# A change to a kernel

A Trainium2 kernel in raw Bass. Each change is traced through the code before it is run; then its result is given, and at the end why.

## The inputs

From the reference program:

~~~python
D_MODEL = 1024
BATCH = 1
SEQ = 1024
DEPTH = 2
GRID_W = 64
CTX_LEN = 256
N_MIXERS = 2
N_LAYERS_A = (DEPTH + 1) // 2
N_LAYERS_B = DEPTH // 2
N_MOD = 6
NA_HEADS = 16
NA_HEAD_DIM = D_MODEL // NA_HEADS
WIN_H = 8
WIN_W = 16
LRU_WIDTH = D_MODEL
LRU_BLOCKS = 4
LRU_BLOCK_W = LRU_WIDTH // LRU_BLOCKS
CONV_W = 4
LRU_C = 8.0
N_GROUPS = 4
EXPERTS_PER_GROUP = 8
N_EXPERTS = N_GROUPS * EXPERTS_PER_GROUP
TOP_K = 2
EXPERT_FF = 512
MOE_BLOCK = 128
EPS = 1e-6
kernel_name = "hybrid_na_rglru_hmoe_dit"
_drawn_inputs = setup_inputs
def setup_inputs(seed: int = 0) -> dict:
    key = jax.random.key(seed)
    ks = jax.random.split(key, 32)
    D = D_MODEL
    f32 = jnp.float32
    def nrm(k, shape, s):
        return jax.random.normal(k, shape, f32) * s
    u = jax.random.uniform(ks[17], (N_LAYERS_B, 2, LRU_WIDTH), f32, minval=0.9, maxval=0.999)
    return {
        "x": nrm(ks[0], (BATCH, SEQ, D), 1.0),
        "c": nrm(ks[1], (BATCH, D), 1.0),
        "ctx": nrm(ks[2], (BATCH, CTX_LEN, D), 1.0),
        "c_ctx": nrm(ks[3], (D,), 1.0),
        "ada_w": nrm(ks[4], (DEPTH, D, N_MOD * D), D ** -0.5),
        "ada_b": nrm(ks[5], (DEPTH, N_MOD * D), 0.02),
        "norm_g": 1.0 + nrm(ks[6], (DEPTH, 2, D), 0.02),
        "na_w_qkv": nrm(ks[7], (N_LAYERS_A, D, 3 * D), D ** -0.5),
        "na_b_qkv": nrm(ks[8], (N_LAYERS_A, 3 * D), 0.02),
        "na_rpb": nrm(ks[9], (N_LAYERS_A, NA_HEADS, 2 * WIN_H - 1, 2 * WIN_W - 1), 0.5),
        "na_w_o": nrm(ks[10], (N_LAYERS_A, D, D), D ** -0.5),
        "na_b_o": nrm(ks[11], (N_LAYERS_A, D), 0.02),
        "lru_w_in": nrm(ks[12], (N_LAYERS_B, D, 2 * LRU_WIDTH), D ** -0.5),
        "lru_b_in": nrm(ks[13], (N_LAYERS_B, 2 * LRU_WIDTH), 0.02),
        "lru_conv_w": nrm(ks[14], (N_LAYERS_B, CONV_W, LRU_WIDTH), CONV_W ** -0.5),
        "lru_conv_b": nrm(ks[15], (N_LAYERS_B, LRU_WIDTH), 0.02),
        "lru_w_gate": nrm(ks[16], (N_LAYERS_B, 2, 2, LRU_BLOCKS, LRU_BLOCK_W, LRU_BLOCK_W), LRU_BLOCK_W ** -0.5),
        "lru_b_gate": nrm(ks[18], (N_LAYERS_B, 2, 2, LRU_WIDTH), 0.02),
        "lru_lambda": jnp.log(u) - jnp.log1p(-u),
        "lru_w_o": nrm(ks[19], (N_LAYERS_B, LRU_WIDTH, D), LRU_WIDTH ** -0.5),
        "lru_b_o": nrm(ks[20], (N_LAYERS_B, D), 0.02),
        "moe_w_group": nrm(ks[21], (DEPTH, D, N_GROUPS), D ** -0.5),
        "moe_b_group": nrm(ks[22], (DEPTH, N_GROUPS), 0.01),
        "moe_w_expert": nrm(ks[23], (DEPTH, N_GROUPS, D, EXPERTS_PER_GROUP), D ** -0.5),
        "moe_b_expert": nrm(ks[24], (DEPTH, N_GROUPS, EXPERTS_PER_GROUP), 0.01),
        "moe_w1": nrm(ks[25], (DEPTH, N_EXPERTS, D, EXPERT_FF), D ** -0.5),
        "moe_w3": nrm(ks[26], (DEPTH, N_EXPERTS, D, EXPERT_FF), D ** -0.5),
        "moe_w2": nrm(ks[27], (DEPTH, N_EXPERTS, EXPERT_FF, D), EXPERT_FF ** -0.5),
        "final_g": 1.0 + nrm(ks[28], (D,), 0.02),
    }
def setup_inputs(seed=0):
    import zlib
    import numpy as np
    out = dict(_drawn_inputs(seed))
    spreads = {}
    factors = {'lru_b_gate': 6.827, 'lru_b_o': 4.926, 'moe_b_expert': 4.04, 'final_g': 2.714}
    for name, (base, spread) in spreads.items():
        noise = np.random.default_rng([zlib.crc32(name.encode()), seed]).standard_normal(out[name].shape)
        drawn = base * np.exp(spread * noise) if base else spread * noise
        out[name] = __import__('jax').numpy.asarray(drawn.astype(out[name].dtype))
    for name, factor in factors.items():
        out[name] = (out[name] * factor).astype(out[name].dtype)
    return out
~~~

## The kernel

This version passes the check below. Parts that the changes do not touch are left out, as marked.

~~~python
from contextlib import ExitStack
import numpy as np
import concourse.bass as bass
from concourse import mybir
F32 = mybir.dt.float32
F32R = mybir.dt.float32r
I32 = mybir.dt.int32
ALU = mybir.AluOpType
ACT = mybir.ActivationFunctionType
AX = mybir.AxisListType.X
P = 128
D = 1024
KD = D // P
L = 1024
C = 256
N = L + C
NTL, NTC = L // P, C // P
NT = NTL + NTC
# ... lines 19 to 21 left out
HEADS, HD = 16, 64
PAIRS = HEADS // 2
WIN_H, WIN_W = 8, 16
GROUPS, EPG = 4, 8
EXPERTS = GROUPS * EPG
FF = 512
KF = FF // P
NR = GROUPS + EXPERTS
STRIP = 32
# ... lines 31 to 36 stand in the diff
MAGIC = 12582912.0
C_IOT = EPG
C_TOK = C_IOT + ITEMS
C_PERM = C_TOK + NT
C_K31 = C_PERM + EXPERTS
C_ALL = C_K31 + EXPERTS
NMOD = 6
EPS = 1e-6
# ... lines 45 to 59 left out
def row_to_all(ap_1d, n):
    return bass.AP(tensor=ap_1d.tensor, offset=ap_1d.offset, ap=[[0, P], [1, n]])
def expand(ap, *spots):
    dims = [list(d) for d in ap.ap]
    for place, size in spots:
        dims.insert(place, [0, size])
    return bass.AP(tensor=ap.tensor, offset=ap.offset, ap=dims)
def program(nc, A, out):
    root = ExitStack()
    with root:
        def sbuf(stack, name, shape, dt=F32):
            return stack.enter_context(nc.sbuf_tensor(name, shape, dt))
# ... lines 72 to 76 left out
        def gather_sem(name):
            return root.enter_context(nc.semaphore(name))
        def semaphores_anew():
            nums = sorted(s.num for s in taken)
            first = [n for n in nums if n - 1 not in nums]
            last = [n for n in nums if n + 1 not in nums]
# ... lines 83 to 94 left out
        PS = root.enter_context(nc.psum_tensor("PS", [P, 8, 512], F32))
        banks = lambda a, n: flat(PS[:, a:a + n, :])
        ident = sbuf(root, "ident", [P, P])
        ones = sbuf(root, "ones", [P, P])
        ltri = sbuf(root, "ltri", [P, P])
        epst = sbuf(root, "epst", [P, 1])
        cst, qcol = sbuf(root, "cst", [P, C_ALL]), sbuf(root, "qcol", [P, 1])
# ... lines 102 to 109 left out
        LOCAL = 3 * P
# ... lines 111 to 132 left out
        def modulation(hT, first, room):
            slab, qT, kT, VT, V, bq, mask, sl_in, w_ps, w_used, m_out, mo = first
            with ExitStack() as st:
# ... lines 136 to 161 left out
                with nc.Block() as block:
                    @block.sync
                    def _(sp):
# ... lines 165 to 183 left out
                    def _(g):
                        g.memset(ones[:, :], 1.0).then_inc(k_id, 1)
                        g.memset(epst[:, :], EPS).then_inc(k_id, 1)
                        g.memset(ident[:, :], 0.0).then_inc(k_id, 1)
                        g.wait_ge(k_id, 3)
                        g.affine_select(out=ident[:, :], in_=ident[:, :], compare_op=ALU.not_equal, fill=1.0,
                                        base=0, pattern=[[-1, P]], channel_multiplier=1).then_inc(k_done, 1)
                        g.affine_select(out=ltri[:, :], in_=ones[:, :], compare_op=ALU.is_gt, fill=0.0,
                                        base=0, pattern=[[1, P]], channel_multiplier=-1).then_inc(k_done, 1)
                        for q in range(4):
                            g.wait_ge(k_done, q + 2)
                            g.memset(qcol[32 * q:32 * q + 32, :], float(q)).then_inc(k_done, 1)
                        g.wait_ge(k_done, 6)
                        g.iota(csi[:, 0:EPG], pattern=[[-1, EPG]], base=EPG, channel_multiplier=0).then_inc(k_io, 1)
                        g.iota(csi[:, C_IOT:C_IOT + ITEMS], pattern=[[1, ITEMS]], base=0, channel_multiplier=0).then_inc(k_io, 1)
                        g.iota(csi[:, C_TOK:C_TOK + NT], pattern=[[P, NT]], base=0, channel_multiplier=1).then_inc(k_io, 1)
                        for o in range(2):
                            g.iota(csi[:, C_PERM + o:C_PERM + EXPERTS:2], pattern=[[-1 if o else 1, EPG], [2 * EPG, 2]],
                                   base=o * (2 * EPG - 1), channel_multiplier=0).then_inc(k_io, 1)
                        g.iota(csi[:, C_K31:C_ALL], pattern=[[-1, EXPERTS]], base=EXPERTS - 1, channel_multiplier=0).then_inc(k_io, 1)
# ... lines 204 to 226 left out
                    def _(a):
# ... lines 228 to 248 left out
                        a.sem_inc(w_used, 1)
# ... lines 250 to 273 left out
                    def _(v):
# ... lines 275 to 299 left out
                        v.tensor_copy(cst[:, :], csi[:, :]).then_inc(k_cst, 1)
# ... lines 301 to 330 left out
                        for g in range(NG):
# ... lines 332 to 335 left out
                            for j in range(QT):
                                q = slice(32 * j, 32 * j + 2)
                                v.tensor_tensor(mo[g % 2][q, :], PS[q, g % 2, :], ab[q, g % 2, :], ALU.add).then_inc(m_ready, 1)
# ... lines 339 to 352 left out
                    def _(t):
# ... lines 354 to 369 left out
                        def turn(n):
# ... lines 371 to 435 left out
        def attention(hT, OT, first):
            slab, qT0, kT0, VT, V0, bq, mask, sl_in, w_ps, w_used, m_out, mo = first
            with ExitStack() as st:
# ... lines 439 to 441 left out
                tab = [[sbuf(st, f"rpb_tab{b}{j}", [P, 2 * LOCAL]) for j in range(2)] for b in range(2)]
# ... lines 443 to 449 left out
                a_passed, v_passed, sp_passed = (sem(f"at_{x}_passed") for x in ("act", "dve", "sp"))
# ... lines 451 to 455 left out
                def whole(t, j):
                    (l0, nl), (c0, nc_) = place(t, j)
                    return l0, nl + nc_
# ... lines 459 to 464 left out
                with nc.Block() as block:
                    @block.sync
                    def _(sp):
                        def load_pair(h, first=False):
                            if not first:
                                for m, last_use in ((2, ("V", 4)), (1, ("K", 4)), (0, ("Q", 4))):
                                    sp.wait_ge(w_ps, NU * (h - 1) + USE[last_use] + 1)
                                    sp.sem_inc(sp_passed, 1)
                                    sp.dma_start(slab[m][:, :, :], slab_of(bass.ds(h, 1), m)).then_inc(sl_in[m], 16)
                            for j in range(2):
                                if not first:
                                    sp.wait_ge(bt_ok, 4 * (h - 1) + 2 * j + 2)
                                    sp.sem_inc(sp_passed, 1)
                                sp.dma_start(raw[j][:, :], A["rpb_t"][bass.ds(2 * h + j, 1)].rearrange("o p n -> (o p) n")
                                             ).then_inc(rb_in[j], 16)
                        def clear_slots(h):
                            n, rows = SLOTS // PAIRS, 74
                            dst = ys_d[bass.ds(h * n, n), :].rearrange("(i p) d -> p i d", p=rows)
                            sp.dma_start(dst, expand(zero[0:rows, :], (1, n // rows))).then_inc(cl_ok, 16)
# ... lines 484 to 491 left out
                    def _(g):
                        g.memset(zero[:, :], 0.0).then_inc(zr_ok, 1)
                        def table(h, hp, j, first):
# ... lines 495 to 497 left out
                            for w in range(2):
                                g.tensor_tensor(tab[hp][j][:, w * LOCAL:(w + 1) * LOCAL], mask[:, w, :], raw[j][:, :],
                                                ALU.subtract).then_inc(bt_ok, 1)
# ... lines 501 to 512 left out
                    def _(a):
                        a.sem_inc(oe_ok, 1)
                        def evac(h, hp, i):
# ... lines 516 to 519 left out
                            a.sem_inc(a_passed, 1)
# ... lines 521 to 536 left out
                        def pair(h, hp, last):
                            for t in range(NT):
# ... lines 539 to 550 left out
                                a.sem_inc(a_passed, 1)
# ... lines 552 to 558 left out
                    def _(v):
# ... lines 560 to 564 left out
                        def least(h, hp, t, link):
                            for j in range(2):
# ... lines 567 to 576 left out
                                v.sem_inc(v_passed, 1)
# ... lines 578 to 598 left out
                    def _(pe):
                        def scores(h, hp, t):
                            q = qT[hp][:, t * P:(t + 1) * P]
                            tiles = local_tiles(t)
                            for ctx in (True, False):
                                for j in range(2):
                                    rows = slice(j * HD, (j + 1) * HD)
# ... lines 606 to 665 left out
        def projection(l, nt, Z, w_o, b_o, RL):
            n_pairs = nt // 2
            with ExitStack() as st:
# ... lines 669 to 679 left out
                nm = lambda s: sem(f"{s}_p{l}")
                wo_in = [nm(f"wo_in{h}") for h in range(2)]
                wr_in, rows_in, rows_ok, bg_ok = nm("wr_in"), nm("rows"), nm("gain"), nm("bg")
# ... lines 683 to 687 left out
                with nc.Block() as block:
                    @block.sync
                    def _(sp):
# ... lines 691 to 694 left out
                        sp.dma_start(bo[:, :], row_to_all(b_o, D)).then_inc(rows_in, 16)
# ... lines 696 to 705 left out
                        sp.dma_start(rbias[:, GROUPS:NR], row_to_all(A["moe_b_expert"][l, 0, :], EXPERTS)).then_inc(wr_in, 16)
# ... lines 707 to 714 left out
                        if nt > NTL:
                            for j in range(2):
                                sp.wait_ge(x1_ok, NTL + j - 1)
                                load_x(j, A["ctx"][0, j * P:(j + 1) * P, :])
                    @block.gpsimd
                    def _(g):
# ... lines 721 to 731 left out
                    def _(v):
                        v.wait_ge(rows_in, 128)
# ... lines 734 to 738 left out
                        def tile(n, j, w, first=False):
# ... lines 740 to 749 left out
                            v.sem_inc(sum_ok, 1)
# ... lines 751 to 759 left out
                        def logits(n):
                            v.wait_ge(rt_ok, n + 1)
                            dst = RL[:, bass.ds(n, 1), :].rearrange("p o n -> p (o n)")
                            v.tensor_tensor(dst, PS[:, 6, 0:NR], rbias[:, :], ALU.add).then_inc(rl_ok, 1)
# ... lines 764 to 776 left out
                    def _(a):
                        def tile(n, j, rows, first=False):
                            a.wait_ge(x1_ok, n + 1)
                            a.dma_start(x1_d[rows, :], x1[j][:, :]).then_inc(x_out[j], 16)
# ... lines 781 to 785 left out
                            a.dma_start(h2_d[rows, :], hb[j][:, :]).then_inc(h_out[j], 16)
# ... lines 787 to 803 left out
                    def _(t):
                        def product(n):
                            if n >= 2:
                                t.wait_ge(x1_ok, n - 1)
                            for h in range(2):
                                if n == 0:
                                    t.wait_ge(wo_in[h], 16)
                                for k in range(KD):
                                    mm = t.matmul(PS[:, 2 * (n % 2) + h, :], Z[:, k, n * P:(n + 1) * P],
                                                  wo[:, k, h * 512:(h + 1) * 512], start=(k == 0), stop=(k == KD - 1))
                            mm.then_inc(op_ok, 1)
                        def route(n):
# ... lines 816 to 818 left out
                            for k in range(KD):
                                mm = t.matmul(PS[:, 6, 0:NR], ht[n % 2][:, k, :], wr[:, k, :], start=(k == 0), stop=(k == KD - 1))
# ... lines 821 to 824 left out
                            if n + 1 < nt:
                                product(n + 1)
                            if n:
                                route(n - 1)
                            transposes(t, n, n % 2, hb, h_ok, 4, ev_ok, tr_ok)
                        route(nt - 1)
        def moe(l, nt, RL, tabs, ng):
            dst, w01 = tabs
# ... lines 833 to 840 stand in the diff
                                      (("xT", QD), ("th", P), ("u", P), ("hid", P), ("hidT", P)))
                y = [sbuf(st, f"y_{l}{h}", [P, D]) for h in range(2)]
                carved, room = [0], flat(wt[WBUF - 1][:, :, :])
                def T(*shape):
                    n = int(np.prod(shape))
                    ap = room[:, carved[0]:carved[0] + n]
                    carved[0] += n
                    assert carved[0] <= NCH * CHUNK
                    names = "abcd"[:len(shape)]
                    return ap.rearrange(f"p ({' '.join(names)}) -> p {' '.join(names)}", **dict(zip(names, shape)))
                gl, el, m4 = T(nt, GROUPS), T(nt, GROUPS, EPG), T(nt, GROUPS)
                e8, m8, oh0, oh1 = T(nt, EPG), T(nt, EPG), T(nt, EPG), T(nt, EPG)
                gmax, gsum, best, v0, v1 = (T(nt) for _ in range(5))
                goh = T(nt, GROUPS)
# ... lines 855 to 869 stand in the diff
                g_in = [gather_sem(f"rows{j}_m{l}") for j in range(DEEP)]
                ib_ok, xT_ok, th_ok, u_ok, hid_ok, hT_ok, y_ok = (nm(x) for x in ("ib", "xT", "tanh", "u", "hid", "hidT", "y"))
                passed, a_passed, sp_passed = nm("passed"), nm("act_passed"), nm("sp_passed")
                io8, iot, tok = cst[:, 0:EPG], cst[:, C_IOT:C_IOT + ITEMS], cst[:, C_TOK:C_TOK + nt]
                perm, k31 = cst[:, C_PERM:C_PERM + EXPERTS], cst[:, C_K31:C_K31 + EXPERTS]
                w13v, w2v = A["w13"][l], A["w2s"][l]
                h2v = h2_d.rearrange("n (q c) -> (n q) c", q=4)
                UP, DOWN = 3, 4
                most = dict(min_val=1, max_val=ITEMS // ROUND)
                span = dict(min_val=2, max_val=ITEMS - 6)
                with nc.Block() as block:
                    @block.sync
                    def _(sp):
                        load_gate(sp, rows_in, l, 1)
                        if l == 1:
                            sp.dma_start(ng[:, :], row_to_all(A["final_g"], D)).then_inc(rows_in, 16)
                        else:
                            load_rows(sp, rows_in, l + 1, 0, A["norm_g"][l + 1, 0, :], ng[:, :])
                        def chunk(e, b, q):
                            view = w13v[bass.ds(e, 1), q] if q < 4 else w2v[bass.ds(e, 1), q - 4]
                            sp.dma_start(wt[b][:, q, :], view.rearrange("o p c -> (o p) c")).then_inc(w_in[b][q], 16)
                        def reload(r, b):
                            e = sp.value_load(ert[0:1, bass.ds(r, 1)], min_val=0, max_val=EXPERTS - 1)
                            over = sp.value_load(bnd[0:1, bass.ds(r - 2, 1)], **span)
                            for q in range(NCH):
                                sp.wait_ge(used[q], over + (1 if q == NCH - 1 else 0))
                                sp.sem_inc(sp_passed, 1)
                                chunk(e, b, q)
                        sp.wait_ge(tab_ok, 1)
                        for b in range(WBUF):
                            e = sp.value_load(ert[0:1, b:b + 1], min_val=0, max_val=EXPERTS - 1)
                            if b == WBUF - 1:
                                sp.wait_ge(idx_ok, 1)
                            for q in range(NCH):
                                chunk(e, b, q)
# ... lines 905 to 912 stand in the diff
                        g.wait_ge(idx_ok, 1)
                        count = g.value_load(npi[0:1, 0:1], **most)
                        def gather(n, j):
                            g.tensor_copy(ib[j][:, :], idx[:, bass.ds(n, 1)]).then_inc(ib_ok, 1)
                            g.wait_ge(ib_ok, n + 1)
                            g.sem_inc(passed, 1)
                            g.indirect_dma_start(out=xg[j][:, :], out_offset=None, in_=h2v,
                                                 in_offset=bass.IndirectOffsetOnAxis(ap=ib[j][:, :], axis=0)).then_inc(g_in[j], 16)
                        for j in range(DEEP):
                            gather(j, j)
                        with g.Fori(0, count) as i:
                            for j in range(ROUND):
                                g.wait_ge(xT_ok, ROUND * i + j + 1)
                                gather(ROUND * i + DEEP + j, j % DEEP)
# ... lines 927 to 929 left out
                    def _(a):
# ... lines 931 to 934 left out
                        a.wait_ge(tab_ok, 1)
                        count = a.value_load(npi[0:1, 0:1], **most)
                        a.sem_inc(y_ok, 1)
                        for h in range(2):
                            a.sem_inc(y_out[h], 16)
                        def tanh(n):
                            a.wait_ge(used[3], n + 1)
                            a.wait_ge(hid_ok, n + 1)
                            a.activation(th[:, :], PS[:, UP, 0:P], ACT.Tanh, scale=0.5).then_inc(th_ok, 1)
                        def result(n, j, buf):
                            a.wait_ge(used[5], n + 2)
                            for g in range(4):
                                ins = a.activation(buf[STRIP * j:STRIP * (j + 1), g * QD:(g + 1) * QD],
                                                   PS[32 * g:32 * g + 32, DOWN, 0:QD], ACT.Copy)
                            ins.then_inc(y_ok, 1)
                        tanh(0)
                        with a.Fori(0, count) as i:
                            for h in range(2):
                                for j in range(DEEP):
                                    n = ROUND * i + DEEP * h + j
# ... lines 955 to 959 left out
                                a.dma_start(ys_d[bass.ds((ROUND * i + DEEP * h) * STRIP, P), :], y[h][:, :]).then_inc(y_out[h], 16)
                        for h in range(2):
                            a.wait_ge(y_out[h], 16 * count + 16)
                        a.sem_inc(a_passed, 1)
                    @block.tensor
                    def _(t):
                        t.wait_ge(a_ok, 1)
                        w = (nt + 1) * EXPERTS
                        t.matmul(PS[:, 0, 0:w], ltri[:, :], flat(A2), start=True, stop=False)
                        for k in range(nt):
                            mm = t.matmul(PS[:, 0, (k + 1) * EXPERTS:w].rearrange("p (r e) -> p r e", e=EXPERTS), ones[:, :],
                                          expand(A2[:, k, :], (1, nt - k)), start=False, stop=(k == nt - 1))
                        mm.then_inc(cn_ok, 1)
                        e32 = slice(0, EXPERTS)
                        def spread(col):
# ... lines 975 to 984 stand in the diff
                                for g in range(4):
# ... lines 986 to 991 stand in the diff
                            t.wait_ge(hid_ok, n + 1)
                            for q in range(4):
                                if turn is not None:
                                    t.wait_ge(w_in[b][q], 16 * turn + 16)
                                for c in range(2):
                                    k = 2 * q + c
                                    for g in range(4):
                                        mm = t.matmul(PS[32 * g:32 * g + 32, UP, 0:QD], xT[:, k * 32:k * 32 + 32],
                                                      wt[b][:, q, c * 1024 + g * QD:c * 1024 + g * QD + QD],
                                                      start=(k == 0), stop=(k == KD - 1))
                                mm.then_inc(used[q], 1)
                        def down(n, b, turn=None):
                            t.wait_ge(hT_ok, n + 1)
                            t.wait_ge(y_ok, n + 1)
                            for q in range(4, 6):
                                if turn is not None:
                                    t.wait_ge(w_in[b][q], 16 * turn + 16)
                                for c in range(2):
                                    k = 2 * (q - 4) + c
                                    for g in range(4):
                                        mm = t.matmul(PS[32 * g:32 * g + 32, DOWN, 0:QD], hT[:, k * 32:k * 32 + 32],
                                                      wt[b][:, q, c * 1024 + g * QD:c * 1024 + g * QD + QD],
                                                      start=(k == 0), stop=(k == KF - 1))
# ... lines 1015 to 1045 stand in the diff
                    def _(v):
                        n_ = [0]
                        def link(ins):
                            n_[0] += 1
                            ins.then_inc(dv, 1)
                            v.wait_ge(dv, n_[0])
                        def first_best(val, mx, mask, hot, width):
                            link(v.tensor_reduce(mx, val, AX, ALU.max))
                            link(v.tensor_tensor(mask, val, expand(mx, (2, width)), ALU.is_equal))
                            link(v.tensor_tensor(mask, mask, expand(io8[:, 0:width], (1, nt)), ALU.mult))
                            link(v.tensor_reduce(best, mask, AX, ALU.max))
                            link(v.tensor_tensor(hot, mask, expand(best, (2, width)), ALU.is_equal))
                        def whole(x):
                            link(v.tensor_scalar(x, x, MAGIC, None, ALU.add))
                            link(v.tensor_scalar(x, x, MAGIC, None, ALU.subtract))
                        link(v.memset(one32, 1.0))
                        link(v.memset(bndf[:, 0:1], 0.0))
# ... lines 1063 to 1065 left out
                        v.tensor_tensor(gl, gl, expand(gmax, (2, GROUPS)), ALU.subtract).then_inc(d_ok, 1)
                        rle = RL[:, 0:nt, GROUPS:NR].rearrange("p t (g e) -> p t g e", g=GROUPS)
                        link(v.tensor_tensor(el, rle, expand(goh, (3, EPG)), ALU.mult))
# ... lines 1069 to 1073 left out
                        v.tensor_tensor(v1, v1, v0, ALU.subtract).then_inc(d_ok, 1)
                        for k, oh in enumerate((oh0, oh1)):
                            link(v.tensor_tensor(OH[:, k, :, :].rearrange("p t (g e) -> p t g e", g=GROUPS),
                                                 expand(goh, (3, EPG)), expand(oh, (2, GROUPS)), ALU.mult))
                        v.tensor_tensor(A2[:, 0:nt, :], OH[:, 0, :, :], OH[:, 1, :, :], ALU.add).then_inc(a_ok, 1)
                        v.wait_ge(e_ok, 2)
                        link(v.tensor_reduce(gsum, m4, AX, ALU.add))
                        link(v.tensor_scalar(v0, v1, 1.0, None, ALU.add))
                        link(v.tensor_tensor(v0, v0, gsum, ALU.mult))
                        link(v.reciprocal(w01[:, 0, :], v0))
                        link(v.tensor_tensor(w01[:, 1, :], w01[:, 0, :], v1, ALU.mult))
                        e32 = slice(0, EXPERTS)
# ... lines 1086 to 1097 stand in the diff
                        v.wait_ge(t_ok, 1)
# ... lines 1099 to 1112 stand in the diff
                        link(v.tensor_scalar(flat(itm), flat(df), 1.0 / STRIP, -31.0 / 64, ALU.mult, ALU.add))
                        whole(flat(itm))
                        link(v.scalar_tensor_tensor(out=flat(tin), in0=flat(itm), scalar=-float(STRIP), in1=flat(df),
                                                    op0=ALU.mult, op1=ALU.add))
                        link(v.tensor_tensor(OHt, expand(flat(tin), (2, STRIP)), expand(iot[:, 0:STRIP], (1, NA)), ALU.is_equal))
                        for k in range(2):
                            link(v.tensor_tensor(OHt[:, k * nt:k * nt + nt, :], OHt[:, k * nt:k * nt + nt, :],
# ... lines 1120 to 1128 stand in the diff
                        v.sem_inc(hid_ok, 1)
                        def rows_T(n, j, turn):
                            v.wait_ge(g_in[j], 16 * turn + 16)
                            v.transpose(xT[:, :], xg[j][:, :]).then_inc(xT_ok, 1)
                        def hidden(n):
                            v.wait_ge(th_ok, n + 1)
                            v.scalar_tensor_tensor(out=u[:, :], in0=th[:, :], scalar=1.0, in1=PS[:, UP, 0:P],
                                                   op0=ALU.add, op1=ALU.mult).then_inc(u_ok, 1)
                            v.wait_ge(u_ok, n + 1)
                            v.scalar_tensor_tensor(out=hid[:, :], in0=u[:, :], scalar=0.5, in1=PS[:, UP, P:2 * P],
                                                   op0=ALU.mult, op1=ALU.mult).then_inc(hid_ok, 1)
                            v.wait_ge(used[5], n + 1)
# ... lines 1141 to 1143 left out
                        with v.Fori(0, count) as i:
                            for j in range(ROUND):
                                n = ROUND * i + j
                                v.wait_ge(used[3], n + 1)
                                rows_T(n + 1, (j + 1) % DEEP, 2 * i + (j + 1) // DEEP)
                                hidden(n)
        def combine(l, nt, tabs, ng, hT):
            dst, w01 = tabs[0], tabs[1]
            last = hT is None
            with ExitStack() as st:
                bufs = lambda name, shape, dt=F32: [sbuf(st, f"{name}_c{l}{j}", shape, dt) for j in range(2)]
                ib, wb = bufs("ib", [P, 2], I32), bufs("wb", [P, 2])
# ... lines 1156 to 1158 left out
                nm = lambda s: sem(f"{s}_c{l}")
                x_in, x_out, h_out = ([nm(f"{s}{j}") for j in range(2)] for s in ("x_in", "x_out", "h_out"))
                y_in = [gather_sem(f"y_in{j}_c{l}") for j in range(2)]
                rows_ok, ib_ok, y_used, x2_ok = nm("gain"), nm("ib"), nm("y_used"), nm("x2")
                sum_ok, sqrt_ok, h_ok, tr_ok, ev_ok, dv, passed = (nm(s) for s in ("sum", "sqrt", "h", "tr", "ev", "dve", "passed"))
                norm_ok, rs_ok = nm("normed"), nm("rs")
                with nc.Block() as block:
                    @block.sync
                    def _(sp):
                        for j in range(2):
                            sp.dma_start(xt[j][:, :], x1_d[j * P:(j + 1) * P, :]).then_inc(x_in[j], 16)
                        with sp.Fori(1, nt // 2) as i:
                            for j in range(2):
                                sp.wait_ge(x2_ok, 2 * i + j - 1)
                                sp.dma_start(xt[j][:, :], x1_d[bass.ds((2 * i + j) * P, P), :]).then_inc(x_in[j], 16)
                    @block.gpsimd
                    def _(g):
                        def gather(n, j):
                            g.wait_ge(y_used, n + 1)
                            for k in range(2):
                                g.tensor_copy(ib[j][:, k:k + 1], dst[:, k, bass.ds(n, 1)]).then_inc(ib_ok, 1)
                            g.wait_ge(ib_ok, 2 * n + 2)
                            g.sem_inc(passed, 1)
# ... lines 1182 to 1189 left out
                    def _(v):
                        v.sem_inc(y_used, 2)
# ... lines 1192 to 1243 left out
                    def _(a):
# ... lines 1245 to 1259 left out
                        def store(n, j, rows):
                            if last:
                                a.wait_ge(h_ok, n + 1)
                                a.dma_start(out[0, rows, :], hb[j][:, :]).then_inc(h_out[j], 16)
# ... lines 1264 to 1273 left out
                        rows = lambda n: bass.ds(n * P, P)
# ... lines 1275 to 1290 left out
                        for j in range(2):
                            a.wait_ge(h_out[j] if last else x_out[j], 8 * nt)
                    if not last:
                        @block.tensor
                        def _(t):
                            t.sem_inc(ev_ok, 2)
# ... lines 1297 to 1301 left out
        def recurrent(hT, zT, yb):
# ... lines 1303 to 1306 left out
            with ExitStack() as st:
# ... lines 1308 to 1321 left out
                up_ok, pad_ok, u_ok = sem("up"), sem("pads"), sem("uT")
# ... lines 1323 to 1325 left out
                sp_passed = sem("lru_sp_passed")
# ... lines 1327 to 1332 left out
                with nc.Block() as block:
                    @block.sync
                    def _(sp):
# ... lines 1336 to 1341 left out
                        def load(b, first):
                            if not first:
                                sp.wait_ge(u_ps, 2 * b)
                                sp.sem_inc(sp_passed, 1)
                            sp.dma_start(wu[:, :, :], wiv[:, :, bass.ds(LW + b * LBW, LBW)]).then_inc(wu_in, 16)
                            if first:
                                params()
                            if not first:
                                sp.wait_ge(y_ps, 2 * b)
                                sp.sem_inc(sp_passed, 1)
                            sp.dma_start(wy[:, :, :], wiv[:, :, bass.ds(b * LBW, LBW)]).then_inc(wy_in, 16)
                            if not first:
                                sp.wait_ge(i_ps, 4 * b + 1)
                                sp.sem_inc(sp_passed, 1)
# ... lines 1356 to 1362 left out
                    def _(a):
                        for s in (tr_ok, ti_ok, y2_ok):
                            a.sem_inc(s, 1)
# ... lines 1366 to 1412 left out
                    def _(v):
# ... lines 1414 to 1437 left out
                        for o in range(2):
                            once(v.memset(UP[o][:, :], 0.0))
                            v.sem_inc(pad_ok, 1)
                        v.sem_inc(c_ok, 1)
                        v.sem_inc(z_ok, 1)
                        v.sem_inc(hd_ok, 1)
                        v.sem_inc(hd_ok, 1)
                        def conv(b, o, link):
# ... lines 1446 to 1459 left out
                            v.sem_inc(pad_ok, 1)
                            v.sem_inc(u_ok, 1)
# ... lines 1462 to 1477 left out
                        def scan(b, o, d, link):
# ... lines 1479 to 1483 left out
                            turn = back if d else (lambda ap: ap)
# ... lines 1485 to 1489 left out
                            v.sem_inc(hd_ok, 1)
# ... lines 1491 to 1511 left out
                    def _(t):
# ... lines 1513 to 1529 left out
                        t.sem_inc(i_ps, 1)
# ... lines 1531 to 1550 left out
        with ExitStack() as layer:
            RL = sbuf(layer, "RL0", [P, NT, NR])
            tabs = routing_tables(layer, 0, NT)
            with ExitStack() as att:
                hT = sbuf(att, "hT", [P, KD, N])
                OT = sbuf(att, "OT", [P, KD, N])
                with ExitStack() as heads:
                    first = first_pair(heads)
# ... lines 1559 to 1589 left out
def strips(w1, w3, w2):
    up = lambda w: np.asarray(w).reshape(2, EXPERTS, 4, 8, 32, 4, P).transpose(0, 1, 3, 2, 4, 5, 6)
# ... lines 1592 to 1612 left out
~~~

## The check

Each version is built for the chip and then run in the instruction-level simulator with its race detector on. The run must end, and the outputs must be finite and agree with the reference within bounds. A version can fail by a data race, a semaphore race, a deadlock, NaN or inf, wrong values, a read of memory that it has not written, or a refusal by the build. The simulator fills memory that was never written with NaN and refuses most reads of bytes that still belong to an earlier tile.

## Change 1, to the kernel above

~~~diff
--- before.py
+++ after.py
@@ -31,6 +31,8 @@
 ITEMS = 148
 DEEP = 4
 ROUND = 2 * DEEP
+QUAD = 4
+MORE = 40
 SLOTS = ITEMS * STRIP
 NCH, CHUNK, WBUF = 6, 2048, 3
 QD = D // 4
@@ -833,8 +835,9 @@
             NA = 2 * nt
             with ExitStack() as st:
                 wt = [sbuf(st, f"wt{l}{b}", [P, NCH, CHUNK]) for b in range(WBUF)]
-                idx, ert, bnd, npi = (sbuf(st, f"{x}_{l}", [P, w], I32) for x, w in
-                                      (("idx", ITEMS), ("ert", EXPERTS), ("bnd", EXPERTS + 1), ("npi", 1)))
+                idx, ert, bnd, npi, eo, over_o = (sbuf(st, f"{x}_{l}", [P, w], I32) for x, w in
+                                                  (("idx", ITEMS), ("ert", EXPERTS), ("bnd", EXPERTS + 1), ("npi", 3),
+                                                   ("eo", MORE), ("over", MORE)))
                 ib = [sbuf(st, f"ib_{l}{j}", [P, 1], I32) for j in range(DEEP)]
                 xg = [sbuf(st, f"xg_{l}{j}", [P, QD]) for j in range(DEEP)]
                 xT, th, u, hid, hT = (sbuf(st, f"{x}_{l}", [P, w]) for x, w in
@@ -855,15 +858,19 @@
                 OH, prod = T(2, nt, EXPERTS), T(2, nt, EXPERTS)
                 A2, prb = T(nt + 1, EXPERTS), T(nt, EXPERTS)
                 blk, key, base, one32, j32 = (T(EXPERTS) for _ in range(5))
-                kcol, bcol, pos, rank = (T(1) for _ in range(4))
+                kcol, bcol, pos, rank, scol, mcol, ovc, lo_c, hi_c = (T(1) for _ in range(9))
+                lim, delta, H2 = T(EXPERTS), T(EXPERTS), T(MORE)
+                late = T(nt, EXPERTS)
                 gt, Z, H = T(EXPERTS), T(EXPERTS), T(EXPERTS)
-                bndf, npf = T(EXPERTS + 1), T(1)
+                bndf, npf, overf = T(EXPERTS + 1), T(3), T(MORE)
                 df, itm, tin = T(2, nt), T(2, nt), T(2, nt)
                 OHt, OHi, idf = T(NA, STRIP), T(NA, ITEMS), T(ITEMS)
                 nm = lambda s: sem(f"{s}_m{l}")
                 dv, d_ok, e_ok, a_ok, cn_ok, z_ok, t_ok, g_ok, b_ok, o_ok, i_ok = (
                     nm(x) for x in ("dve", "diff", "exp", "assigned", "counts", "order", "tables", "later", "bases", "hot", "index"))
-                rows_in, tab_ok, idx_ok = nm("rows"), nm("tab"), nm("idx")
+                rows_in, tab_ok, idx_ok, h2_ok, eo_ok, tab2_ok = nm("rows"), nm("tab"), nm("idx"), nm("hot2"), nm("experts2"), nm("tab2")
+                single = (lambda r: r % QUAD == QUAD - 1) if nt > NTL else (lambda r: r % QUAD >= QUAD - 2)
+                few = sum(single(r) for r in range(EXPERTS))
                 w_in = [[nm(f"w{b}{q}") for q in range(NCH)] for b in range(WBUF)]
                 used = [nm(f"used{q}") for q in range(NCH)]
                 y_out = [nm(f"y_out{h}") for h in range(2)]
@@ -905,8 +912,17 @@
                         with sp.Fori(1, EXPERTS // WBUF) as i:
                             for b in range(WBUF):
                                 reload(WBUF * i + b, b)
-                        for r in range(EXPERTS // WBUF * WBUF, EXPERTS):
+                        for r in range(EXPERTS // WBUF * WBUF, EXPERTS - 1):
                             reload(r, r % WBUF)
+                        sp.wait_ge(tab2_ok, 1)
+                        rest = sp.value_load(npi[0:1, 1:2], min_val=1, max_val=MORE)
+                        with sp.Fori(0, rest) as i:
+                            e = sp.value_load(eo[0:1, bass.ds(i, 1)], min_val=0, max_val=EXPERTS - 1)
+                            over = sp.value_load(over_o[0:1, bass.ds(i, 1)], min_val=2, max_val=ITEMS)
+                            for q in range(NCH):
+                                sp.wait_ge(used[q], over + (1 if q == NCH - 1 else 0))
+                                sp.sem_inc(sp_passed, 1)
+                                chunk(e, (EXPERTS - 1) % WBUF, q)
                         sp.wait_ge(rows_in, 48 if l == 1 else 112)
                     @block.gpsimd
                     def _(g):
@@ -975,10 +991,14 @@
                             return expand(col[e32, 0], (1, P))
                         t.wait_ge(z_ok, 1)
                         t.matmul(PS[:, 1, 0:32], spread(cst[:, C_TOK:C_TOK + 1]), Z[e32, :], start=True, stop=True)
-                        t.matmul(PS[:, 1, 32:64], spread(bcol), Z[e32, :], start=True, stop=True)
-                        t.matmul(PS[:, 1, 64:96], spread(rank), ident[e32, e32], start=True, stop=True).then_inc(t_ok, 1)
+                        t.matmul(PS[:, 1, 32:64], spread(mcol), Z[e32, :], start=True, stop=True)
+                        t.matmul(PS[:, 1, 64:96], spread(rank), ident[e32, e32], start=True, stop=True)
+                        t.matmul(PS[:, 1, 192:193], spread(ovc), ones[e32, 0:1], start=True, stop=True)
+                        t.matmul(PS[:, 1, 128:160], spread(mcol), ident[e32, e32], start=True, stop=True)
+                        t.matmul(PS[:, 1, 160:192], spread(ovc), ltri[e32, e32], start=True, stop=True)
+                        t.matmul(PS[e32, 1, 193:194], ltri[e32, e32], ovc[e32, :], start=True, stop=True).then_inc(t_ok, 1)
                         t.wait_ge(g_ok, 1)
-                        t.matmul(PS[:, 1, 96:128], spread(bcol), H[e32, :], start=True, stop=True).then_inc(b_ok, 1)
+                        t.matmul(PS[:, 1, 96:128], spread(mcol), H[e32, :], start=True, stop=True).then_inc(b_ok, 1)
                         for k in range(2):
                             t.wait_ge(o_ok, k + 1)
                             for a_ in range(k * nt, k * nt + nt):
@@ -986,6 +1006,9 @@
                                     mm = t.matmul(PS[32 * g:32 * g + 32, 2, 0:ITEMS], OHt[:, a_, :], OHi[:, a_, :],
                                                   start=(a_ == 0), stop=(a_ == NA - 1))
                         mm.then_inc(i_ok, 1)
+                        t.wait_ge(h2_ok, 1)
+                        t.matmul(PS[:, 1, 256:256 + MORE], spread(cst[:, C_TOK:C_TOK + 1]), H2[e32, :],
+                                 start=True, stop=True).then_inc(eo_ok, 1)
                         t.sem_inc(used[5], 1)
                         def up(n, b, turn=None):
                             t.wait_ge(xT_ok, n + 1)
@@ -1015,31 +1038,34 @@
                                 mm.then_inc(used[q], 1)
                         def bound(r):
                             return t.value_load(bnd[0:1, bass.ds(r, 1)], **span)
-                        def expert(r, b, turn, lo, hi):
-                            first = turn if b < WBUF - 1 else turn + 1
-                            with t.Fori(lo + 1, hi) as n:
-                                up(n, b)
-                                down(n - 1, b, turn)
-                            up(hi, (b + 1) % WBUF, first)
-                            down(hi - 1, b)
+                        def expert(j, turn, lo, hi, last=False):
+                            b, nb = j % WBUF, (j + 1) % WBUF
+                            first = turn + 1 if nb == 0 else turn
+                            if not single(j):
+                                with t.Fori(lo + 1, hi) as n:
+                                    up(n, b)
+                                    down(n - 1, b, turn)
+                            if not last:
+                                up(hi, nb, first)
+                            down(hi - 1, b, turn if single(j) else None)
                         t.wait_ge(tab_ok, 1)
                         up(0, 0, 0)
-                        with t.Fori(0, EXPERTS // WBUF) as i:
-                            for b in range(WBUF):
-                                lo = t.value_load(bnd[0:1, bass.ds(WBUF * i + b, 1)], min_val=0, max_val=ITEMS - 6)
-                                expert(WBUF * i + b, b, i, lo, bound(WBUF * i + b + 1))
-                        R = EXPERTS // WBUF * WBUF
-                        for r in range(R, EXPERTS):
-                            lo, hi = bound(r), bound(r + 1)
-                            if r + 1 < EXPERTS:
-                                expert(r, r - R, EXPERTS // WBUF, lo, hi)
-                            else:
-                                with t.Fori(lo + 1, hi) as n:
-                                    up(n, r - R)
-                                    down(n - 1, r - R, EXPERTS // WBUF)
-                                down(hi - 1, r - R)
-                                t.wait_ge(used[3], hi)
-                                t.wait_ge(used[5], hi + 1)
+                        TURN = WBUF * QUAD
+                        with t.Fori(0, EXPERTS // TURN) as i:
+                            for j in range(TURN):
+                                lo = t.value_load(bnd[0:1, bass.ds(TURN * i + j, 1)], min_val=0, max_val=ITEMS - 6)
+                                expert(j, QUAD * i + j // WBUF, lo, bound(TURN * i + j + 1))
+                        for r in range(EXPERTS // TURN * TURN, EXPERTS - 1):
+                            expert(r, r // WBUF, bound(r), bound(r + 1), last=(r == EXPERTS - 2))
+                        t.wait_ge(tab2_ok, 1)
+                        rest = t.value_load(npi[0:1, 1:2], min_val=1, max_val=MORE)
+                        begin = t.value_load(bnd[0:1, EXPERTS - 1:EXPERTS], **span)
+                        with t.Fori(0, rest) as i:
+                            up(begin + i, (EXPERTS - 1) % WBUF, i + (EXPERTS - 1) // WBUF)
+                            down(begin + i, (EXPERTS - 1) % WBUF, i + (EXPERTS - 1) // WBUF)
+                        total = t.value_load(npi[0:1, 2:3], min_val=2, max_val=ITEMS)
+                        t.wait_ge(used[3], total)
+                        t.wait_ge(used[5], total + 1)
                         t.sem_inc(used[3], ROUND)
                         t.sem_inc(used[5], ROUND - 1)
                     @block.vector
@@ -1086,12 +1112,19 @@
                         v.wait_ge(cn_ok, 1)
                         link(v.tensor_scalar(blk, PS[:, 0, nt * EXPERTS:(nt + 1) * EXPERTS], 1.0 / STRIP, 31.0 / 64, ALU.mult, ALU.add))
                         whole(blk)
-                        link(v.tensor_scalar(blk, blk, 2.0, None, ALU.max))
                         link(v.scalar_tensor_tensor(out=key, in0=blk, scalar=float(EXPERTS), in1=k31, op0=ALU.mult, op1=ALU.add))
                         link(v.tensor_tensor_reduce(j32[e32, :], key[e32, :], ident[e32, e32], 1.0, 0.0, ALU.mult, ALU.add, kcol[e32, :]))
                         link(v.tensor_tensor_reduce(j32[e32, :], blk[e32, :], ident[e32, e32], 1.0, 0.0, ALU.mult, ALU.add, bcol[e32, :]))
                         link(v.tensor_scalar(gt[e32, :], key[e32, :], kcol[e32, :], None, ALU.is_gt))
                         link(v.tensor_reduce(pos[e32, :], gt[e32, :], AX, ALU.add))
+                        link(v.tensor_scalar(scol[e32, :], pos[e32, :], float(EXPERTS - few), None, ALU.is_ge))
+                        link(v.tensor_scalar(mcol[e32, :], bcol[e32, :], 2.0, -1.0, ALU.max, ALU.add))
+                        link(v.tensor_scalar(ovc[e32, :], bcol[e32, :], -1.0, 0.0, ALU.add, ALU.max))
+                        link(v.scalar_tensor_tensor(out=lo_c[e32, :], in0=scol[e32, :], scalar=-1.0, in1=mcol[e32, :],
+                                                    op0=ALU.mult, op1=ALU.mult))
+                        link(v.scalar_tensor_tensor(out=mcol[e32, :], in0=mcol[e32, :], scalar=1.0, in1=lo_c[e32, :],
+                                                    op0=ALU.add, op1=ALU.add))
+                        link(v.tensor_tensor(ovc[e32, :], ovc[e32, :], scol[e32, :], ALU.mult))
                         link(v.tensor_scalar(Z[e32, :], perm[e32, :], pos[e32, :], None, ALU.is_equal))
                         link(v.tensor_tensor_reduce(j32[e32, :], Z[e32, :], iot[e32, e32], 1.0, 0.0, ALU.mult, ALU.add, rank[e32, :]))
                         v.sem_inc(z_ok, 1)
@@ -1099,14 +1132,23 @@
                         link(v.tensor_copy(ert[:, :], PS[:, 1, 0:32]))
                         link(v.tensor_tensor_scan(bndf[:, 1:EXPERTS + 1], one32, PS[:, 1, 32:64], 0.0, ALU.mult, ALU.add))
                         link(v.tensor_copy(bnd[:, :], bndf))
-                        link(v.tensor_scalar(npf, bndf[:, EXPERTS:EXPERTS + 1], 1.0 / ROUND, 0.5 - 0.5 / ROUND, ALU.mult, ALU.add))
-                        whole(npf)
+                        link(v.tensor_scalar(npf[:, 1:2], PS[:, 1, 192:193], 1.0, None, ALU.add))
+                        link(v.tensor_tensor(npf[:, 2:3], bndf[:, EXPERTS:EXPERTS + 1], PS[:, 1, 192:193], ALU.add))
+                        link(v.tensor_scalar(npf[:, 0:1], npf[:, 2:3], 1.0 / ROUND, 0.5 - 0.5 / ROUND, ALU.mult, ALU.add))
+                        whole(npf[:, 0:1])
                         v.tensor_copy(npi[:, :], npf).then_inc(tab_ok, 1)
                         v.tensor_scalar(H[e32, :], PS[e32, 1, 64:96], rank[e32, :], None, ALU.is_gt).then_inc(g_ok, 1)
                         v.wait_ge(b_ok, 1)
                         link(v.tensor_scalar(base, PS[:, 1, 96:128], float(STRIP), None, ALU.mult))
-                        link(v.tensor_tensor(prb, PS[:, 0, 0:nt * EXPERTS].rearrange("p (t e) -> p t e", e=EXPERTS),
-                                             expand(base, (1, nt)), ALU.add))
+                        link(v.tensor_scalar(lim, PS[:, 1, 128:160], float(STRIP), None, ALU.mult))
+                        link(v.tensor_scalar(delta, PS[:, 1, 160:192], bndf[:, EXPERTS:EXPERTS + 1], float(STRIP), ALU.add, ALU.mult))
+                        link(v.tensor_tensor(delta, delta, lim, ALU.subtract))
+                        link(v.tensor_tensor(delta, delta, base, ALU.subtract))
+                        before = PS[:, 0, 0:nt * EXPERTS].rearrange("p (t e) -> p t e", e=EXPERTS)
+                        link(v.tensor_tensor(late, before, expand(lim, (1, nt)), ALU.is_ge))
+                        link(v.tensor_tensor(late, late, expand(delta, (1, nt)), ALU.mult))
+                        link(v.tensor_tensor(prb, before, expand(base, (1, nt)), ALU.add))
+                        link(v.tensor_tensor(prb, prb, late, ALU.add))
                         link(v.tensor_tensor(prod, OH, expand(prb, (1, 2)), ALU.mult))
                         link(v.tensor_reduce(df, prod, AX, ALU.add))
                         link(v.tensor_copy(flat(dst[:, :, :]), flat(df)))
@@ -1120,9 +1162,20 @@
                                                  expand(tok, (2, STRIP)), ALU.mult))
                             v.tensor_tensor(OHi[:, k * nt:k * nt + nt, :], expand(itm[:, k, :], (2, ITEMS)),
                                             expand(iot, (1, nt)), ALU.is_equal).then_inc(o_ok, 1)
+                        link(v.tensor_scalar(lo_c[e32, :], PS[e32, 1, 193:194], 1.0, None, ALU.add))
+                        link(v.tensor_tensor(hi_c[e32, :], lo_c[e32, :], ovc[e32, :], ALU.add))
+                        link(v.tensor_scalar(H2[e32, :], iot[e32, 0:MORE], lo_c[e32, :], None, ALU.is_ge))
+                        v.scalar_tensor_tensor(out=H2[e32, :], in0=iot[e32, 0:MORE], scalar=hi_c[e32, :], in1=H2[e32, :],
+                                               op0=ALU.is_lt, op1=ALU.mult).then_inc(h2_ok, 1)
+                        link(v.tensor_scalar(overf, iot[:, 0:MORE], bndf[:, EXPERTS:EXPERTS + 1], -1.0, ALU.add, ALU.add))
+                        link(v.tensor_copy(overf[:, 0:1], bndf[:, EXPERTS - WBUF:EXPERTS - WBUF + 1]))
+                        link(v.tensor_copy(over_o[:, :], overf))
                         v.wait_ge(i_ok, 1)
                         link(v.tensor_scalar(idf, PS[:, 2, 0:ITEMS], 4.0, qcol[:, :], ALU.mult, ALU.add))
                         v.tensor_copy(idx[:, :], idf).then_inc(idx_ok, 1)
+                        v.wait_ge(eo_ok, 1)
+                        link(v.tensor_copy(eo[:, :], PS[:, 1, 256:256 + MORE]))
+                        v.tensor_copy(eo[:, 0:1], ert[:, EXPERTS - 1:EXPERTS]).then_inc(tab2_ok, 1)
                         v.wait_ge(idx_ok, 1)
                         v.wait_ge(tab_ok, 1)
                         count = v.value_load(npi[0:1, 0:1], **most)
~~~

### Trace

1. The hunks in order.
- Constants: `QUAD = 4`, `MORE = 40`.
- SBUF: `npi` grows to 3 columns; `eo` and `over_o` of 40 int32 are new.
- Carved scratch: adds `scol, mcol, ovc, lo_c, hi_c`, `lim`, `delta`, `H2`, `late`, wider `npf`, `overf`. New semaphores `h2_ok`, `eo_ok`, `tab2_ok`; new `single` and `few`.
- Sync queue: expert 31 leaves `reload`; a loop of `rest` trips loads buffer 1 from `eo` and `over_o`.
- PE tables: `mcol` replaces `bcol`; new products in bank 1 at 128:160, 160:192, 192, 193, and 256:296 from `H2`.
- PE main loop: turns of 12 experts, singles without an inner loop, a closing loop of `rest` items.
- DVE: the split into main and overflow strips, late destinations, `H2`, `overf`, `eo`.

2. Space. With nt = 10 the carving runs: 810 floats through `goh`, 2090 after `prod`, 2762 after `prb`, 2922 after the five rows of 32, 2931 after nine columns. Then `lim` and `delta` reach 2995, `H2` occupies 2995..3034, `late` ends at 3355, `H` at 3451, `overf` at 3527, `tin` at 3587, and `idf` at 7335. The assertion allows 12288. The SBUF tensors grow by 328 bytes per partition, too little to settle by a sum here.

3. Does the static rule `single(r)` match the data's `scol`? The iotas give `perm` = 0, 15, 16, 31, 1, 14, 17, 30, and so on to 7, 8, 23, 24. Places with r % 4 == 3 hold positions 24..31, and r % 4 == 2 holds 16..23. Layer 0 has `few` = 8, so the threshold is 24; layer 1 has 16, so it is 16. Both match.

4. Strip counts. For an ordinary expert `mcol` = (max(b,2) - 1) + 1 + 0. For a single, (b' - 1) + 1 - (b' - 1) = 1. `ovc` = max(b - 1, 0) times `scol`. So bnd[1] ≥ 2, which meets the `span` minimum. Layer 1's 16 smallest experts own at most half of 2048 assignments: at most 32 + 16 strips, less 16 main ones where every expert is occupied, about 32. `MORE` of 40 holds that.

5. Destinations. `delta` = 32*(bndf[32] + earlier overflow) - lim - base, and a late token gets before + base + delta, which is the overflow start plus before - lim. `ltri` is nonzero for column > row, so the prefix at 160:192 is exclusive; the product at 193 gives the same per expert row. `H2` is 1 for prefix + 1 ≤ i < prefix + 1 + ovc, so `eo[i]` names the overflow expert and column 0 is then replaced by `ert[31]`. This agrees with the item order.

6. Operand rules. Each new DVE instruction has at most one PSUM tensor input, for example `npf[:, 2:3]` from `bndf` and PS 192. PSUM writes come from PE only, in fp32. The bank-1 products are each a whole group (`start=True, stop=True`), so clearing written-bits harms no partial sum; the Trainium skill's PSUM page says that clearing leaves the data.

7. Could PE's write to bank 1 at 256:296 meet a DVE read of bank 1? DVE's last earlier read is `lo_c` from PS 193, linked, before `.then_inc(h2_ok, 1)`. PE waits `h2_ok`. The next DVE read of bank 1 follows `v.wait_ge(eo_ok, 1)`. Between them DVE reads bank 2 after `i_ok`. This closes.

8. PE main loop. i = 0, j = 0: buffer 0, turn 0, next buffer 1, first = 0. j = 2: next buffer 0, first = 1. i = 1, j = 11: expert 23, buffer 2, turn 7, next turn 8. After the two turns come experts 24..30; expert 30 skips the next `up`. A single runs `up(hi)` then `down(hi - 1, b, turn)`, so its chunks 4 and 5 are waited for. An ordinary expert has at least one inner trip, which waits for them.

9. Closing loop. Expert 31 is turn 10 of buffer 1: PE waits 16*10 + 16, and SP's eleventh load into buffer 1 supplies it. `over_o[0]` = bnd[29], exactly the former r - 2. For i ≥ 1, `over_o[i]` = bnd[32] - 1 + i = begin + i, since expert 31 has one strip. SP thus reloads after item begin + i - 1, and PE's `up` and `down` of that item supply the counts, with `used[5]` offset by one. No cycle appears: `up(n)` needs hidden n - 1, and `down(n)` needs hidden n and result n - 1. The ACT loop's order is partly left out, but either order of `tanh(n + 1)` and `result(n)` admits this.

10. Table ownership. `npi` is written before `tab_ok`; `over_o` and `eo` before `tab2_ok`. SP and PE wait on both before reading. This closes.

11. Is every carved tile dead before its memory is reused? `room = flat(wt[WBUF - 1][:, :, :])` makes the scratch lie inside `wt[2]`. SP reloads that buffer behind:
`if b == WBUF - 1: sp.wait_ge(idx_ok, 1)`.
With CHUNK = 2048, `H2` at floats 2995..3034 lies in chunk q = 1 of `wt[2]`. For nt = 8 it is 330 + 324 = 654 for the first rows, then OH/prod 1024, A2/prb 544, 160, 9, 64: about 2450, also chunk 1.

12. Step 11's nt = 8 sum needs correcting. The first rows through `goh` are 32 + 256 + 32 + 256 + 40 + 32 = 648, so `H2` begins at 648 + 1024 + 544 + 160 + 9 + 64 = 2449. It is still in chunk 1.

13. Who reads `H2`, and when? PE, in
`t.matmul(PS[:, 1, 256:256 + MORE], spread(cst[:, C_TOK:C_TOK + 1]), H2[e32, :], ...).then_inc(eo_ok, 1)`,
issued after `mm.then_inc(i_ok, 1)`. DVE does `v.wait_ge(i_ok, 1)`, computes `idf`, writes `idx` with `.then_inc(idx_ok, 1)`, and only then `v.wait_ge(eo_ok, 1)`. So `idx_ok` carries PE's progress up to the bank-2 products, not to the `H2` product. SP, having seen `tab_ok` and `idx_ok`, starts the DMA into `wt[2][:, 1, :]`. PE's read signals only `eo_ok`; SP learns of that through `tab2_ok`, awaited long after this load.

14. Can another chain supply the order? `h2_ok` covers DVE's write of `H2`, not PE's read. PE's later `used` increments are waited on first in `reload(3, 0)`, after the `wt[2]` loads are issued. PE program order after the `i_ok` product gives SP nothing, because no increment after it reaches SP first. In time PE would probably read early, but no semaphore holds the DMA for it. The pair is a read and a write of the same SBUF bytes, unordered in both layers.

15. Other late scratch: `overf`, `bndf`, `idf`, `lo_c` and `hi_c` are all consumed on DVE before `idx_ok`, with `link` waits. `OHt` and `OHi` end with `i_ok`. The copies after `eo_ok` touch `eo`, `ert` and PSUM, outside `wt[2]`. Only `H2` is exposed.

16. Weighing. Arithmetic, turn numbers, bank 1 and the closing loop hold up. The one fault is the `H2` matmul read against the first load of `wt[2]`, chunk 1: the order is missing on every schedule, though the bad timing is only possible. A race detector should report it in layer 0, ahead of any output comparison. The forecast is a data race.

Verdict before the run: it fails with a data race (chance of passing: 10 in 100).

### Result

The version failed with a data race.

~~~text
RaceCondition: Single-core race (core 0)
WRITE(wt02) without proper synchronization with prior op READ(wt02) which is PE instruction #3372, but this WRITE is only synchronized with PE instructions through #3371. The current op is SDMA packets on HWDGE queue of SP (qSPDynamicHW) engines 0,1,2,3,4,5,6,7,8,9,10,11,12,13,14,15 (#150 on engine 0).
Prior Instruction I-6773 :  PE Matmult wait:S[hot2_m0]>=1 out=[dt.float32@PS_set+768:[[4096, 128], [1, 40]]] in=[dt.float32@wt02_set+2995:[[12288, 32], [1, 40]], dt.float32@cst_set+156:[[230, 32], [0, 128]]] start_tensor_calc=True stop_tensor_calc=True tile_size=(32, 128) tile_position=(0, 0)  update:S[experts2_m0]++1
Current Instruction I-5967 :  SP DMACopy out=[dt.float32@wt02_set+2048:[[12288, 128], [1, 2048]], R64[SP_bcreg0_lo:SP_bcreg0_hi]] in=[dt.float32@in_w13_set:R[SP_tmp_5965][[2048, 128], [1, 2048]], R64[SP_bcreg0_lo:SP_bcreg0_hi]] queue=qSPDynamicHW mode=Copy oob_is_err=True cce_op=AluOpType.bypass single_packet=False ant_dge_precooked=True  update:S[w21_m0]+=16
~~~

## Trying a fix

Steps 11 to 14 found this. READ(wt02), PE #3372, is the H2 product of layer 0 at offset 2995, issued on hot2_m0; the WRITE is the chunk 1 DMA covering 2048 to 4095. `idx_ok` passes PE only through #3371, the last `i_ok` product. It must also cover `eo_ok`, before `idx` is written.

~~~diff
--- before.py
+++ after.py
@@ -1173,6 +1173,6 @@
                         v.wait_ge(i_ok, 1)
                         link(v.tensor_scalar(idf, PS[:, 2, 0:ITEMS], 4.0, qcol[:, :], ALU.mult, ALU.add))
+                        v.wait_ge(eo_ok, 1)
                         v.tensor_copy(idx[:, :], idf).then_inc(idx_ok, 1)
-                        v.wait_ge(eo_ok, 1)
                         link(v.tensor_copy(eo[:, :], PS[:, 1, 256:256 + MORE]))
                         v.tensor_copy(eo[:, 0:1], ert[:, EXPERTS - 1:EXPERTS]).then_inc(tab2_ok, 1)
~~~

DVE now sees `eo_ok` before the instruction that raises `idx_ok`, so the DMA into `wt[2]` is ordered after the H2 read in both layers. No cycle arises: the H2 product needs only `h2_ok`, raised earlier, and PE reaches it before any item work. No bytes or counts change. The risk left is a second fault in the closing loop or the overflow tables, which the race hid; the recount of turns and waits found none. Chance of passing: 84 in 100.

The patched version passed the check.

The patched version passed, so `eo_ok` before the `idx` copy orders the load of `wt[2]`, and no second fault showed; it was not run on a chip. The GpSimd gathers, which also wait on `idx_ok`, now wait for the `H2` product without need; `sp.wait_ge(eo_ok, 1)` before that load, untested, would spare them. "needs only `h2_ok`" is false: PE must first pass its two `o_ok` waits, both raised earlier.

## Why change 1 failed

The deciding rule comes from the code and the message: a DMA on SP's queue over scratch that PE or DVE reads must be ordered, by the waits ahead of it, after every such reader has completed. Before the change PE's last read of this scratch was the product that raises `i_ok`, so `idx_ok` covered it. On a chip nothing orders the pair either, but the load must first pass two DVE operations and SP; whether it would ever overwrite `H2` in time was not run.

The trace in hindsight. Steps 11, 13 and 14 decided it. Step 11's "330 + 324 = 654" is false: the nt = 8 sum through `goh` is 648, as step 12 says, so `H2` starts at 2449. Step 15's "all consumed on DVE before `idx_ok`, with `link` waits" is false for two: the reader of `hi_c` ends in `.then_inc(h2_ok, 1)`, and the copy that reads `idf` itself raises `idx_ok`. Step 9 leaned on partly left-out ACT lines. The patched version moves only the `eo_ok` wait, so its pass settles for the check's inputs the doubts about counts, bank 1 and the closing loop. Layer 1's race is likely, not named by the message. The trace named no second fault.

To carry over. When a change adds a late reader of scratch that aliases a DMA destination, check that the waits ahead of the DMA cover that reader's completion, directly or through a chain of semaphores, not only that of an earlier instruction on the same engine.
